# A change to a kernel

A Trainium2 kernel in Tile. Each change is traced through the code before it is run; then its result is given, and at the end why.

## The reference

~~~python
import math
import jax, jax.numpy as jnp
from jax import lax
import numpy as np
D_MODEL = 1024
BATCH = 1
SEQ = 2048
DEPTH = 1
CHUNK = 64
BAND_PREV = 8
BAND = (BAND_PREV + 1) * CHUNK
REL_CLIP = 256
N_REL = REL_CLIP + CHUNK
W_A = D_MODEL // 2
HEAD_A = 64
H_A = W_A // HEAD_A
W_B = D_MODEL // 2
HEAD_B = 64
H_B = W_B // HEAD_B
DECAY_LORA = 64
A_LORA = 64
GATE_LORA = 128
D_FF = 4 * D_MODEL
ATT_COLS = 3 * W_A
RWKV_COLS = 3 * W_B + DECAY_LORA + A_LORA + GATE_LORA
GATE_COLS = 2 * D_MODEL
IN_COLS = ATT_COLS + RWKV_COLS + GATE_COLS
RMS_EPS = 1e-6
GN_EPS = HEAD_B * 1e-5
NEG_INF = -1e30
kernel_name = "chunked_attn_rwkv7_gated_hybrid"
def rms_norm(x, g):
    xf = x.astype(jnp.float32)
    y = xf * lax.rsqrt(jnp.mean(xf * xf, axis=-1, keepdims=True) + RMS_EPS)
    return (y * g.astype(jnp.float32)).astype(x.dtype)
def chunk_band_attention(q, k, v, rel_bias):
    b, s, h, d = q.shape
    nc = s // CHUNK
    qc = q.reshape(b, nc, CHUNK, h, d)
    pad = ((0, 0), (BAND_PREV * CHUNK, 0), (0, 0), (0, 0))
    kp = jnp.pad(k, pad).reshape(b, nc + BAND_PREV, CHUNK, h, d)
    vp = jnp.pad(v, pad).reshape(b, nc + BAND_PREV, CHUNK, h, d)
    kb = jnp.concatenate([kp[:, o:o + nc] for o in range(BAND_PREV + 1)], axis=2)
    vb = jnp.concatenate([vp[:, o:o + nc] for o in range(BAND_PREV + 1)], axis=2)
    scores = jnp.einsum('bnqhd,bnkhd->bnhqk', qc, kb).astype(jnp.float32) * (d ** -0.5)
    qi = jnp.arange(CHUNK)[:, None]
    kj = jnp.arange(BAND)[None, :]
    dist = qi + BAND_PREV * CHUNK - kj
    idx = jnp.clip(dist, -(CHUNK - 1), REL_CLIP) + (CHUNK - 1)
    bias = rel_bias.astype(jnp.float32)[:, idx]
    valid = (jnp.arange(nc)[:, None] - BAND_PREV + kj // CHUNK) >= 0
    scores = jnp.where(valid[None, :, None, None, :], scores + bias[None, None], NEG_INF)
    p = jax.nn.softmax(scores, axis=-1)
    out = jnp.einsum('bnhqk,bnkhd->bnqhd', p.astype(vb.dtype), vb)
    return out.reshape(b, s, h * d)
def rwkv7_time_mix(p, shift_mu, w0, w2, a0, a2, g2, k_k, k_a, r_k, ln_x_w, ln_x_b):
    b, s, _ = p.shape
    prev = jnp.pad(p, ((0, 0), (1, 0), (0, 0)))[:, :-1]
    p = p + (prev - p) * shift_mu
    splits = [W_B, 2 * W_B, 3 * W_B, 3 * W_B + DECAY_LORA, 3 * W_B + DECAY_LORA + A_LORA]
    r, k, v, cw, ca, cg = jnp.split(p, splits, axis=-1)
    w_log = -jax.nn.softplus(-(w0 + jnp.tanh(cw) @ w2)) - 0.5
    decay = jnp.exp(-jnp.exp(w_log.astype(jnp.float32)))
    a = jax.nn.sigmoid(a0 + ca @ a2)
    g = jax.nn.sigmoid(cg) @ g2
    def heads(t):
        return t.reshape(b, s, H_B, HEAD_B).astype(jnp.float32)
    kk = heads(k * k_k)
    kk = kk / jnp.maximum(jnp.sqrt(jnp.sum(kk * kk, axis=-1, keepdims=True)), 1e-12)
    k = k * (1.0 + (a - 1.0) * k_a)
    r_h, k_h, v_h, a_h, w_h = heads(r), heads(k), heads(v), heads(a), heads(decay)
    def step(state, inp):
        r_t, w_t, k_t, v_t, aa_t, bb_t = inp
        sa = jnp.einsum('bhij,bhj->bhi', state, aa_t)
        state = (state * w_t[:, :, None, :] + sa[..., None] * bb_t[:, :, None, :]
                 + v_t[..., None] * k_t[:, :, None, :])
        y = jnp.einsum('bhij,bhj->bhi', state, r_t)
        return state, y
    xs = tuple(jnp.moveaxis(t, 1, 0) for t in (r_h, w_h, k_h, v_h, -kk, kk * a_h))
    init = jnp.zeros((b, H_B, HEAD_B, HEAD_B), jnp.float32)
    _, ys = lax.scan(step, init, xs)
    y = jnp.moveaxis(ys, 0, 1)
    mu = jnp.mean(y, axis=-1, keepdims=True)
    var = jnp.mean(jnp.square(y - mu), axis=-1, keepdims=True)
    yn = (y - mu) * lax.rsqrt(var + GN_EPS)
    gn_w = ln_x_w.reshape(H_B, HEAD_B).astype(jnp.float32)
    gn_b = ln_x_b.reshape(H_B, HEAD_B).astype(jnp.float32)
    yn = yn * gn_w + gn_b
    bonus = jnp.sum(r_h * k_h * r_k.astype(jnp.float32), axis=-1, keepdims=True) * v_h
    out = (yn + bonus) * heads(g)
    return out.reshape(b, s, W_B).astype(p.dtype)
def setup_inputs(seed: int = 0) -> dict:
    key = jax.random.key(seed)
    ks = jax.random.split(key, 24)
    L = DEPTH
    def nrm(k, shape, scale):
        return jax.random.normal(k, shape, jnp.float32) * scale
    return {
        "x": nrm(ks[0], (BATCH, SEQ, D_MODEL), 1.0),
        "pre_mix_g": 1.0 + nrm(ks[1], (L, D_MODEL), 0.05),
        "w_in": nrm(ks[2], (L, D_MODEL, IN_COLS), D_MODEL ** -0.5),
        "gate_bias": nrm(ks[3], (L, GATE_COLS), 0.1),
        "rel_bias": nrm(ks[4], (L, H_A, N_REL), 0.5),
        "shift_mu": jax.random.uniform(ks[5], (L, RWKV_COLS), jnp.float32),
        "w0": jax.random.uniform(ks[6], (L, W_B), jnp.float32, -5.0, 0.5),
        "w2": nrm(ks[7], (L, DECAY_LORA, W_B), 0.1),
        "a0": nrm(ks[8], (L, W_B), 0.1),
        "a2": nrm(ks[9], (L, A_LORA, W_B), A_LORA ** -0.5),
        "g2": nrm(ks[10], (L, GATE_LORA, W_B), GATE_LORA ** -0.5),
        "k_k": 0.85 + nrm(ks[11], (L, W_B), 0.05),
        "k_a": 1.0 + nrm(ks[12], (L, W_B), 0.05),
        "r_k": nrm(ks[13], (L, H_B, HEAD_B), 0.1),
        "ln_x_w": 1.0 + nrm(ks[14], (L, W_B), 0.05),
        "ln_x_b": nrm(ks[15], (L, W_B), 0.05),
        "proj_a": nrm(ks[16], (L, W_A, D_MODEL), W_A ** -0.5),
        "proj_b": nrm(ks[17], (L, W_B, D_MODEL), W_B ** -0.5),
        "w_out": nrm(ks[18], (L, D_MODEL, D_MODEL), D_MODEL ** -0.5),
        "post_mix_g": 1.0 + nrm(ks[19], (L, D_MODEL), 0.05),
        "pre_ffn_g": 1.0 + nrm(ks[20], (L, D_MODEL), 0.05),
        "w_up": nrm(ks[21], (L, D_MODEL, D_FF), D_MODEL ** -0.5),
        "w_down": nrm(ks[22], (L, D_FF, D_MODEL), D_FF ** -0.5),
        "post_ffn_g": 1.0 + nrm(ks[23], (L, D_MODEL), 0.05),
    }
def reference(x, pre_mix_g, w_in, gate_bias, rel_bias, shift_mu, w0, w2, a0, a2, g2,
              k_k, k_a, r_k, ln_x_w, ln_x_b, proj_a, proj_b, w_out, post_mix_g,
              pre_ffn_g, w_up, w_down, post_ffn_g):
    b, s, _ = x.shape
    for l in range(DEPTH):
        h = rms_norm(x, pre_mix_g[l])
        proj = h @ w_in[l]
        p_att = proj[..., :ATT_COLS]
        p_rwkv = proj[..., ATT_COLS:ATT_COLS + RWKV_COLS]
        p_gate = proj[..., ATT_COLS + RWKV_COLS:] + gate_bias[l]
        q, k, v = jnp.split(p_att, 3, axis=-1)
        shp = (b, s, H_A, HEAD_A)
        y_a = chunk_band_attention(q.reshape(shp), k.reshape(shp), v.reshape(shp), rel_bias[l])
        y_b = rwkv7_time_mix(p_rwkv, shift_mu[l], w0[l], w2[l], a0[l], a2[l], g2[l],
                             k_k[l], k_a[l], r_k[l], ln_x_w[l], ln_x_b[l])
        gate_a = jax.nn.sigmoid(p_gate[..., :D_MODEL])
        gate_b = jax.nn.sigmoid(p_gate[..., D_MODEL:])
        merged = gate_a * (y_a @ proj_a[l]) + gate_b * (y_b @ proj_b[l])
        x = x + rms_norm(merged @ w_out[l], post_mix_g[l])
        hf = rms_norm(x, pre_ffn_g[l])
        u = jnp.square(jax.nn.relu(hf @ w_up[l])) @ w_down[l]
        x = x + rms_norm(u, post_ffn_g[l])
    return x
_drawn_inputs = setup_inputs
def setup_inputs(seed=0):
    import zlib
    import numpy as np
    out = dict(_drawn_inputs(seed))
    spreads = {}
    factors = {}
    for name, (base, spread) in spreads.items():
        noise = np.random.default_rng([zlib.crc32(name.encode()), seed]).standard_normal(out[name].shape)
        drawn = base * np.exp(spread * noise) if base else spread * noise
        out[name] = __import__('jax').numpy.asarray(drawn.astype(out[name].dtype))
    for name, factor in factors.items():
        out[name] = (out[name] * factor).astype(out[name].dtype)
    return out
~~~

## The kernel

This version passes the check below. Parts that the changes do not touch are left out, as marked.

~~~python
import math
from contextlib import ExitStack
import concourse.bass as bass
import concourse.tile as tile
from concourse import mybir
from concourse.masks import make_identity
F32 = mybir.dt.float32
BF16 = mybir.dt.bfloat16
F32R = mybir.dt.float32r
AF = mybir.ActivationFunctionType
ALU = mybir.AluOpType
AX = mybir.AxisListType
PSUM = bass.MemoryType.PSUM
DRAM = bass.MemoryType.DRAM
P = 128
D = 1024
KB = D // P
FF = 4096
HW = 512
NP = 4
G = 512
GT = G // P
# ... lines 23 to 34 left out
def advance(steps, n=None):
    while n is None or n > 0:
        if next(steps, steps) is steps:
            return
        n = n and n - 1
class Block:
# ... lines 41 to 44 left out
    def wsplit(self, src, tag, k, n, raw_tag="raw", bufs=2):
# ... lines 46 to 48 left out
        nc.sync.dma_start(raw, src)
# ... lines 50 to 53 left out
    def split(self, hi, lo, src):
        self.nc.scalar.copy(hi, src)
        self.nc.vector.tensor_tensor(lo, src, hi.bitcast(F32), ALU.subtract)
# ... lines 57 to 64 left out
    def dense(self, col):
        wh, wl = self.wsplit(
            self.a["w_in"][:, col : col + P].rearrange("(k p) n -> p k n", p=P), "w", KB, P
        )
        ps = self.pd.tile([P, G], F32, tag="d", name="psd")
        self.mm = self.mm3(ps, [(wh[:, k], wl[:, k], self.h[0][:, k], self.h[1][:, k]) for k in range(KB)])
        return ps
    def rstd(self, pool, ssq, scale, eps, post=None):
        nc = self.nc
        v = pool.tile([P, 1], F32, tag="rs_v", bufs=4, name="rs_v")
        nc.gpsimd.tensor_scalar(v, ssq, scale, eps, ALU.mult, ALU.add)
# ... lines 76 to 82 left out
    def gain(self, pool, src, name, bufs=1):
        t = pool.tile([P, D], F32, tag="gain", bufs=bufs, name=name)
        self.nc.sync.dma_start(t, src[None, :].to_broadcast((P, D)))
        return t
    def transpose_split(self, pt, src, hi, lo, tok):
        nc = self.nc
        for h in range(2):
            ps = pt.tile([P, 4, P], F32, tag="tr", name="pstr")
            for j in range(4):
                k = h * 4 + j
                nc.tensor.transpose(ps[:, j], src[:, k * P : (k + 1) * P], self.ident)
            hv, lv = hi[:, h * 4 : h * 4 + 4, tok], lo[:, h * 4 : h * 4 + 4, tok]
            nc.scalar.copy(hv, ps)
            nc.vector.tensor_tensor(lv, ps, hv.bitcast(F32), ALU.subtract)
    def constants(self, ctx, mixing):
        tc, nc, a = self.tc, self.nc, self.a
        keep = ctx.enter_context(tc.tile_pool(name="const", bufs=1))
        cp = mixing.enter_context(tc.tile_pool(name="mconst", bufs=1, side="right"))
        dp = ctx.enter_context(tc.tile_pool(name="scratch", bufs=1, space=DRAM))
# ... lines 102 to 106 left out
        self.g2c = keep.tile([P, KB], F32, name="g2c")
# ... lines 108 to 119 left out
        nc.vector.scalar_tensor_tensor(
            self.cmat, self.bones, -1.0 / C, self.ident, op0=ALU.mult, op1=ALU.add
# ... lines 122 to 140 left out
        rows = [("gate_bias", 16), ("shift_mu", 14), ("w0", 4), ("a0", 4), ("k_k", 4),
                ("k_a", 4), ("r_k", 4), ("ln_x_w", 4), ("ln_x_b", 4), ("pre_ffn_g", 8)]
        nrow = sum(n for _, n in rows)
# ... lines 144 to 146 left out
        with tc.tile_pool(name="setup", bufs=1, side="right") as sp, \
             tc.tile_pool(name="setup_ps", bufs=1, space=PSUM, side="right") as pp:
            eye = sp.tile([2, 32, 16], F32, name="eye")
# ... lines 150 to 153 left out
            yield
            raw = sp.tile([nrow, P], F32, name="rows")
            at, off = 0, {}
            for name, n in rows:
# ... lines 158 to 161 left out
            for x in ("w2", "a2"):
                raw2.append(sp.tile([P, HW], F32, name="raw2"+x))
# ... lines 164 to 168 left out
            for par in range(2):
# ... lines 170 to 173 left out
                nc.vector.tensor_tensor(
                    self.wl[par][r], raw2[par][r], self.wh[par][r].bitcast(F32), ALU.subtract
                )
            self.build_bias(sp, dp)
            eyeb = sp.tile([2, 512], BF16, name="eyeb")
# ... lines 179 to 188 left out
        def derived(name, src, n, s1, s2=None):
            t = cp.tile([P, n], F32, name=name)
            if s2 is None:
                nc.vector.tensor_scalar(t, src, s1, None, ALU.mult)
            else:
                nc.vector.tensor_scalar(t, src, s1, s2, ALU.mult, ALU.add)
# ... lines 195 to 211 left out
        nc.vector.tensor_copy(self.g2c, view("pre_ffn_g", KB))
# ... lines 213 to 215 left out
        self.x1 = [dp.tile([G, D], F32, name=f"x1_{g}") for g in range(self.NG)]
        self.od = [[dp.tile([P, D], F32, name=f"od{g}_{t}") for t in range(GT)] for g in range(self.NG)]
        self.ht = [dp.tile([P, KB, G], F32, name=f"ht{g}") for g in range(self.NG)]
        self.xd = [[dp.tile([P, 2, G], F32, name=f"xd{q}_{i}") for i in range(FF // P // 4)] for q in range(7)]
        self.wd = [[dp.tile([P, 2, G], F32, name=f"wd{q}_{i}") for i in range(FF // P // 4)] for q in range(4)]
        self.td = [dp.tile([P, 4, KB // 2, G], F32, name=f"td{h}") for h in range(self.NG // 2)]
        self.gd = [dp.tile([P, G], F32, name=f"gd{i}") for i in range(2 * KB)]
        self.md = [dp.tile([P, G], F32, name=f"md{i}") for i in range(KB)]
        self.yd = [dp.tile([P, G], F32, name=f"yd{p}") for p in range(NP)]
        self.bvd = [dp.tile([P, G], F32, name=f"bvd{p}") for p in range(NP)]
    def alloc_h(self):
        hi = self.hp.tile([P, KB, G], F32R, tag="hh", name="hh")
        lo = self.hp.tile([P, KB, G], F32R, tag="hl", name="hl")
        return hi, lo
    def phase_norm(self, g, sp, pt, ahead=2):
        self.h = self.alloc_h()
        gt = self.gain(sp, self.a["pre_mix_g"], "g_pre", ahead if ahead == 2 else 1)
        for t in range(GT):
            x = sp.tile([P, D], F32, tag="x", bufs=ahead, name="x")
            self.nc.sync.dma_start(x, self.a["x"][g * G + t * P : g * G + (t + 1) * P])
            self.norm_tile(sp, pt, x, gt, *self.h, slice(t * P, (t + 1) * P), ahead)
            yield
    def norm_tile(self, sp, pt, x, gt, hi, lo, tok, ahead=2):
        nc = self.nc
        xn = sp.tile([P, D], F32, tag="xn", bufs=ahead, name="xn")
        ssq = sp.tile([P, 1], F32, tag="ssq", bufs=4, name="ssq")
        nc.scalar.activation(xn, x, AF.Square, accum_out=ssq)
        r = self.rstd(sp, ssq, 1.0 / D, RMS_EPS)
        nc.vector.scalar_tensor_tensor(xn, x, r, gt, op0=ALU.mult, op1=ALU.mult)
        self.transpose_split(pt, xn, hi, lo, tok)
    def mix(self, g, blk, out):
# ... lines 247 to 253 left out
        nc.vector.scalar_tensor_tensor(
            out, pr[:, 0:G], self.mu[:, blk : blk + 1], out, op0=ALU.mult, op1=ALU.add
# ... lines 256 to 258 left out
    def lora_wa(self, g):
        nc, lp = self.nc, self.lp
        rows = [slice(0, C), slice(C, P)]
# ... lines 262 to 265 left out
        for par in range(2):
            r, o = rows[par], rows[1 - par]
            t = lp.tile([P, G], F32R, tag="l" + "hl"[par], name="lora")
            nc.scalar.copy(t[r], lw[r])
            nc.vector.tensor_tensor(t[o], lw[r], t[r].bitcast(F32), ALU.subtract)
            self.lo.append(t)
# ... lines 272 to 277 left out
    def lora_g(self, g):
# ... lines 279 to 286 left out
        nc.vector.tensor_scalar(lg, lg, 1.0, 0.5, ALU.add, ALU.mult)
        self.lg = [lp.tile([P, G], F32R, tag="l" + x, name="lora_g") for x in "hl"]
        self.split(*self.lg, lg)
    def rwkv_pre(self, g, p, rp, NA, between=lambda: None):
# ... lines 291 to 307 left out
        nc.vector.tensor_scalar(tw, tw, -0.5 * DEC, -0.5 * DEC, ALU.mult, ALU.add)
        cum = tw
        nc.vector.tensor_tensor_scan(cum, self.reset, tw, 0.0, op0=ALU.mult, op1=ALU.add)
# ... lines 311 to 357 left out
        nc.vector.scalar_tensor_tensor(ta, ta, 1.0, k, op0=ALU.add, op1=ALU.mult)
# ... lines 359 to 379 left out
        for h in range(2):
            src = psv[h * C : h * C + C]
            nc.scalar.copy(SVv[C:P, h, :, 0], src[:, :, 0:C])
            nc.scalar.copy(SVv[0:C, h, :, 1], src[:, :, C:P])
# ... lines 384 to 400 left out
        for h in range(2):
            cs = slice(h * 4, h * 4 + 4)
            both = [self.pa.tile([P, 4, P], F32, tag="a", name="ps_A") for _ in range(2)]
            for j in range(4):
                c = h * 4 + j
                for par, psA in enumerate(both):
# ... lines 407 to 412 left out
            for par, psA in enumerate(both):
# ... lines 414 to 426 left out
    def rwkv_inverse(self, NA, rp):
# ... lines 428 to 435 left out
        for s in range(31):
# ... lines 437 to 444 left out
            nc.vector.tensor_tensor(X[:, s + 1 : 32, 0:m], X[:, s + 1 : 32, 0:m], t, ALU.add)
            yield
# ... lines 447 to 478 left out
    def rwkv_trans(self, p, R):
        nc, xp = self.nc, self.xp
        AR, SV, XT, BR = (R[x] for x in ("AR", "SV", "XT", "BR"))
        rows = [slice(0, C), slice(C, P)]
        halves = [slice(0, 4), slice(4, 8)]
        WA = xp.tile([P, NC, 2, C], F32, tag="WA", bufs=1, name="WA")
        for h, cs in enumerate(halves):
# ... lines 486 to 488 left out
            for par in range(2):
                nc.scalar.copy(WA[rows[par], cs, 0], ps[rows[par], :, par * C : par * C + C])
        ps = self.pa.tile([P, NC, C], F32, tag="a", name="ps_w")
        for c in range(NC):
            for par in range(2):
                ow = rows[1 - par]
                nc.tensor.matmul(ps[rows[par], c], AR[ow, c, par], SV[ow, c, par], start=True, stop=True)
        nc.scalar.copy(WA[:, :, 1], ps)
        yield
        GT = xp.tile([P, NC, C], F32, tag="GT", bufs=1, name="GT")
        for h, cs in enumerate(halves):
            ps = self.pa.tile([P, 4, 2, C], F32, tag="a", name="ps_ug")
            for j in range(4):
                c = h * 4 + j
                for par in range(2):
                    nc.tensor.matmul(ps[rows[par], j], XT[rows[par], c], WA[rows[par], c], start=True, stop=True)
            nc.scalar.copy(GT[:, cs], ps[:, :, 0])
            for par in range(2):
                nc.scalar.copy(SV[rows[par], cs, par], ps[rows[par], :, 1])
        yield
        TQ = xp.tile([P, NC, 2, C], F32, tag="TQ", name="TQ")
        for h, cs in enumerate(halves):
            ps = self.pa.tile([P, 4, 2, C], F32, tag="a", name="ps_tq")
            for j in range(4):
                c = h * 4 + j
                for par in range(2):
                    nc.tensor.matmul(
                        ps[rows[par], j], GT[rows[par], c], BR[rows[par], c, par], start=True, stop=True
                    )
            nc.vector.tensor_tensor(
                TQ[:, cs, 0], ps[:, :, 0], self.id64[:, None, :].to_broadcast((P, 4, C)), ALU.add
            )
            nc.vector.tensor_tensor(TQ[:, cs, 1], ps[:, :, 1], AR[:, cs, 2], ALU.add)
        yield
# ... lines 523 to 525 left out
        for c in range(NC):
            for par in range(2):
                nc.tensor.matmul(ps[rows[par], c], BR[:, c, par, 0], SV[:, c, par], start=True, stop=True)
        nc.vector.tensor_tensor(S0, ps, R["gC"][:, :, None].to_broadcast((P, NC, C)), ALU.mult)
        for c in range(NC):
            for par in range(2):
                nc.tensor.matmul(Y[rows[par], c], BR[:, c, par, 1], SV[:, c, par], start=c == 0, stop=False)
        R["TQ"], R["S0"] = TQ, S0
        R["ST"] = xp.tile([P, NC - 1, C], F32, tag="ST", name="ST")
    def rwkv_chunk(self, p, c, R):
# ... lines 536 to 539 left out
        rows = [slice(0, C), slice(C, P)]
        for r in rows:
            nc.tensor.matmul(ps[r], TQ[r, c, 0], S[r], start=True, stop=True)
        for r in rows:
            nc.tensor.matmul(Y[r, c], TQ[r, c, 1], S[r], start=False, stop=c == NC - 1)
        nc.vector.scalar_tensor_tensor(
            ST[:, c] if c < NC - 1 else self.st[p], ps, R["gC"][:, c : c + 1], R["S0"][:, c],
            op0=ALU.mult, op1=ALU.add,
        )
    def rwkv_post(self, p, R):
# ... lines 550 to 553 left out
        yq = self.tmp("yq").rearrange("p (c t) -> p c t", t=C)
        nc.scalar.activation(yq, Y, AF.Square)
        var = self.sp.tile([P, NC], F32, tag="var", bufs=2, name="var")
        nc.vector.tensor_reduce(var, yq, AX.X, ALU.add)
        nc.gpsimd.tensor_scalar(var, var, 1.0 / C, GN_EPS, ALU.mult, ALU.add)
        rs = self.sp.tile([P, NC], F32, tag="grs", bufs=2, name="grs")
        nc.gpsimd.tensor_tensor(rs, var, self.nhalf, ALU.pow)
        yn = self.tmp("yn").rearrange("p (c t) -> p c t", t=C)
        nc.vector.tensor_tensor(yn, Y, rs[:, :, None].to_broadcast((P, NC, C)), ALU.mult)
        yield
        yf = self.tmp("yf")
        yf3 = yf.rearrange("p (c t) -> p c t", t=C)
        for h in range(2):
            ps = self.pr.tile([C, 4, P], F32, tag="wus", name="ps_yt")
            for j in range(4):
                nc.tensor.transpose(ps[:, j], yn[:, h * 4 + j], self.ident)
            cs = slice(h * 4, h * 4 + 4)
            nc.scalar.activation(
                yf3[0:C, cs], ps[:, :, 0:C], AF.Identity, scale=self.gw[0:C, col], bias=self.gb[0:C, col]
            )
            nc.scalar.activation(
                yf3[C:P, cs], ps[:, :, C:P], AF.Identity, scale=self.gwo[:, col], bias=self.gbo[:, col]
# ... lines 576 to 582 stand in the diff
        nc.gpsimd.dma_start(self.yd[p], yf)
    def gate(self, i):
        nc = self.nc
        ps = self.dense(GATE0 + i * P)
# ... lines 587 to 593 stand in the diff
                return ctx.enter_context(tc.tile_pool(name=name, bufs=bufs, reuse_waits="tile", **kw))
            rp = pool("rw", 3)
            self.tp = pool("rwt", 9)
            self.ip = pool("rwi", 1)
            self.xp = pool("rwx", 2)
            self.lp = pool("rwl", 1)
            self.sp = pool("rws", 2)
            self.pa = pool("rwpa", 2, space=PSUM)
            self.pr = pool("rwpr", 2, space=PSUM)
            self.py = pool("rwpy", 2, space=PSUM)
            def pairs():
                return self.ip.tile([P, 2, NC, C], F32, tag="NA", name="NA")
            gates = iter(range(2 * KB))
            def gate(n=1):
                for i in range(n):
                    i = next(gates, None)
                    if i is not None:
                        self.gate(i)
            def places(plan, act):
                it = iter(plan)
                return lambda: act(next(it, 0))
            def rec_of(NA, Rs, b):
                self.rwkv_blocks(NA, Rs)
                yield
                for q in range(2):
                    yield from self.rwkv_trans(2 * b + q, Rs[q])
                    yield
                yield from self.recurrence(b, Rs)
            self.lora_wa(g)
            NA = pairs()
# ... lines 624 to 626 left out
            for _ in range(2):
                advance(inv, 8)
                gate()
            advance(inv, 6)
            self.lora_g(g)
            advance(inv)
            gate()
            rec = rec_of(NA, Rs, 0)
            NA = pairs()
            between = places(STEPS, lambda n: advance(rec, n))
            nxt = [self.rwkv_pre(g, 2 + q, rp, NA, between) for q in range(2)]
            inv = self.rwkv_inverse(NA, rp)
            for n in (1, 4):
                advance(rec, n)
                gate()
            advance(rec)
            post = [self.rwkv_post(q, Rs[q]) for q in range(2)]
            for p in post:
                advance(p, 1)
            for _ in range(3):
                advance(inv, 8)
                gate()
            advance(inv)
            for p in post:
# ... lines 651 to 669 stand in the diff
                self.rwkv_chunk(2 * b + q, c, Rs[q])
            yield
    def att_pair(self, g, p, beside):
        nc, ap = self.nc, self.ap
        rows = [slice(0, C), slice(C, P)]
        first, lastg = g == 0, g == self.NG - 1
        KK = ap.tile([P, 2, 2, G], F32R, tag="KK", name="KK")
        VV = ap.tile([P, 2, GT, 2, 2, C], F32R, tag="VV", name="VV")
        if not first:
            nc.sync.dma_start(KK[:, :, 0].bitcast(F32), self.kc[p])
            nc.sync.dma_start(VV[:, 0].bitcast(F32), self.vc[p])
        ps = self.dense(ATT0 + p * P)
        QA = ap.tile([P, 2, G], F32R, tag="QA", name="QA")
        QB = ap.tile([P, 2, G], F32R, tag="QB", name="QB")
        for par in range(2):
            rw, ow = rows[par], rows[1 - par]
            nc.scalar.activation(QA[rw, par], ps[rw], AF.Copy, scale=-0.125)
            nc.scalar.activation(QB[ow, par], ps[rw], AF.Copy, scale=-0.125)
            for dst in (QB[rw, par], QA[ow, par]):
                nc.vector.scalar_tensor_tensor(
                    dst, ps[rw], -0.125, QA[rw, par].bitcast(F32), op0=ALU.mult, op1=ALU.subtract
                )
        ps = self.dense(ATT0 + HW + p * P)
        for par in range(2):
            rw, ow = rows[par], rows[1 - par]
            nc.scalar.copy(KK[rw, par, 1], ps[rw])
            nc.vector.tensor_tensor(KK[ow, par, 1], ps[rw], KK[rw, par, 1].bitcast(F32), ALU.subtract)
# ... lines 697 to 703 left out
        for t in range(GT):
            nc.scalar.copy(VV[:, 1, t, :, 0], pv4[:, t])
            nc.vector.tensor_tensor(VV[:, 1, t, :, 1], pv4[:, t], VV[:, 1, t, :, 0].bitcast(F32), ALU.subtract)
# ... lines 707 to 710 left out
        advance(beside, 1)
# ... lines 712 to 714 left out
        for par in range(2):
# ... lines 716 to 718 left out
            for half in range(2):
                PTh, PTl = self.pts[self.npt % 2]
                self.npt += 1
                for b in range(2):
                    qb = half * 2 + b
# ... lines 724 to 730 left out
                    for lo_, w in ((0, h1), (h1, n - h1)):
                        if not w:
                            continue
                        for i, q in enumerate((QA, QB)):
# ... lines 735 to 740 left out
                    nc.vector.tensor_tensor_reduce(
                        sc[:, 0:n], bias[:, s0:640], pss[:, c0 : c0 + n], 1.0, 3.0e38,
                        ALU.add, ALU.min, mn,
# ... lines 744 to 756 left out
                    nc.vector.tensor_tensor(lv, pst[:, 0:nk], hv.bitcast(F32), ALU.subtract)
                kts = [kt for kt in range(6) if not first or half * 2 + kt >= GT]
                terms = [(x, kt) for x in (PTh, PTl) for kt in kts]
                for i, (x, kt) in enumerate(terms):
                    kb = half * 2 + kt
                    st = VV[:, kb // GT, kb % GT, par].rearrange("p s d -> p (s d)")
                    nc.tensor.matmul(pv[:, half], st, x[:, kt], start=i == 0, stop=i == len(terms) - 1)
# ... lines 764 to 766 left out
            nc.vector.tensor_tensor(ya[rows[par]], pvf[0:C], y2, ALU.add)
            if par == 0:
                advance(beside, 1)
    def finish(self, p):
# ... lines 771 to 773 left out
        ya, sm = self.unscaled.pop(p)
# ... lines 775 to 784 left out
    def build_bias(self, sp, dp):
# ... lines 786 to 788 left out
        ext = sp.tile([8, 768], F32, name="ext")
# ... lines 790 to 798 left out
    def load_bias(self, h):
        nc = self.nc
        t = self.ap.tile([P, 640], F32, tag="bias", name="bias")
        rows = self.skew[h][0 : P * 768].rearrange("(q m) -> q m", m=768)
        nc.sync.dma_start(t, rows[:, 127 : 127 + 640])
# ... lines 804 to 806 left out
    def phase_attention(self, g):
        tc, nc = self.tc, self.nc
        self.yctx = ExitStack()
        yp = self.yctx.enter_context(tc.tile_pool(name="ya", bufs=1, side="right", reuse_waits="tile"))
        self.ya = self.alloc_y(yp)
        self.bp = self.yctx.enter_context(tc.tile_pool(name="br", bufs=2, side="right", reuse_waits="tile"))
        with ExitStack() as ctx:
            e = ctx.enter_context
            self.ap = e(tc.tile_pool(name="at", bufs=2, reuse_waits="tile"))
            pp = e(tc.tile_pool(name="atp", bufs=1, reuse_waits="tile"))
            self.psc = e(tc.tile_pool(name="atps", bufs=1, space=PSUM, reuse_waits="tile"))
            self.pt = e(tc.tile_pool(name="atpt", bufs=1, space=PSUM, reuse_waits="tile"))
            self.pv = e(tc.tile_pool(name="atpv", bufs=2, space=PSUM, reuse_waits="tile"))
            self.pts, self.npt = [], 0
            for i in range(2):
# ... lines 822 to 825 left out
                self.pts.append(t)
# ... lines 827 to 831 left out
            )
            self.unscaled = {}
            beside = iter(())
            if g:
                beside = self.residual(
                    g - 1, pp, lambda: self.pd.tile([P, 4, P], F32, tag="d", name="ps_ht")
                )
            for p in range(NP):
                self.att_pair(g, p, beside)
            y = self.load_y()
            self.finish(NP - 1)
            for i in range(KB):
                nc.gpsimd.dma_start(self.md[i], self.branch(y, 1, i))
    def alloc_y(self, yp):
        return [yp.tile([P, NP, G], F32R, tag="y" + x, bufs=1, name="y" + x) for x in "hl"]
    def load_y(self):
        nc, ap = self.nc, self.ap
        hi, lo = [ap.tile([P, NP, G], F32R, tag=t, name="y" + x) for t, x in (("KK", "h"), ("VV", "l"))]
        for p in range(NP):
            y = ap.tile([P, G], F32, tag="y", bufs=1, name="yraw")
            nc.sync.dma_start(y, self.yd[p])
            self.split(hi[:, p], lo[:, p], y)
# ... lines 854 to 860 stand in the diff
        ps = self.pd.tile([P, G], F32, tag="d", name="ps_p")
        self.mm3(ps, [(wh[:, k], wl[:, k], y[0][:, k], y[1][:, k]) for k in range(NP)])
        nc.vector.scalar_tensor_tensor(t, t, 1.0, ps, op0=ALU.add, op1=ALU.mult)
        return t
    def phase_merge(self, g, o, sp, between):
        tc, nc, a = self.tc, self.nc, self.a
        with ExitStack() as ctx:
            e = ctx.enter_context
            cp = e(tc.tile_pool(name="mgc", bufs=1, reuse_waits="tile"))
            po = e(tc.tile_pool(name="mgpo", bufs=4, space=PSUM, reuse_waits="tile"))
            mh = cp.tile([P, KB, G], F32R, name="mh")
            ml = cp.tile([P, KB, G], F32R, name="ml")
            gp = self.gain(sp, a["post_mix_g"], "g_post", 2)
            for i in range(KB):
                mb = self.bp.tile([P, G], F32, tag="mb", bufs=3, name="mb")
                nc.sync.dma_start(mb, self.md[i])
                t = self.branch(self.ya, 0, i)
                nc.vector.tensor_tensor(t, t, mb, ALU.add)
                self.split(mh[:, i], ml[:, i], t)
            self.yctx.close()
            for n in range(2):
                ps = [po.tile([P, 512], F32, tag="o", name="ps_o") for _ in range(GT)]
                for k in range(KB):
                    wh, wl = self.wsplit(a["w_out"][k * P : (k + 1) * P, None, n * 512 : (n + 1) * 512], "w", 1, 512)
                    for t in range(GT):
                        ts = slice(t * P, (t + 1) * P)
                        for j, (l, r) in enumerate(((mh, wh), (mh, wl), (ml, wh))):
                            nc.tensor.matmul(
                                ps[t], l[:, k, ts], r[:, 0], start=k == 0 and j == 0, stop=k == KB - 1 and j == 2
                            )
                    if n == 1 and k % 2 == 0:
                        advance(between, 1)
                ns = slice(n * 512, (n + 1) * 512)
                for t in range(GT):
                    sq = sp.tile([P, 512], F32, tag="sqo", name="sqo")
                    nc.scalar.activation(sq, ps[t], AF.Square, accum_out=self.ssq[:, g, t, n : n + 1])
                    nc.vector.tensor_tensor(o[t][:, ns], ps[t], gp[:, ns], ALU.mult)
            advance(between)
    def residual(self, g, mp, bank):
        nc = self.nc
        for t in range(GT):
            ts = slice(t * P, (t + 1) * P)
            o = mp.tile([P, D], F32, tag="oq", bufs=1, name="o_prev")
            nc.sync.dma_start(o, self.od[g][t])
            x = mp.tile([P, D], F32, tag="xr", bufs=1, name="xr")
            nc.sync.dma_start(x, self.a["x"][g * G + t * P : g * G + (t + 1) * P])
            s = self.ssq[:, g, t]
            nc.gpsimd.tensor_tensor(s[:, 0:1], s[:, 0:1], s[:, 1:2], ALU.add)
            r = self.rstd(mp, s[:, 0:1], 0.25 / D, RMS_EPS, post=0.5)
            nc.vector.scalar_tensor_tensor(x, o, r, x, op0=ALU.mult, op1=ALU.add)
            nc.gpsimd.dma_start(self.x1[g][ts], x)
            ssq = mp.tile([P, 1], F32, tag="ssqo", bufs=4, name="ssq2")
            nc.scalar.activation(o, x, AF.Square, accum_out=ssq)
            r = self.rstd(mp, ssq, 1.0 / D, RMS_EPS)
            nc.scalar.activation(o, x, AF.Copy, scale=r)
            yield
            for h in range(2):
                ps = bank()
# ... lines 919 to 961 stand in the diff
    def first_half(self, g, bp):
        bh, bl = self.b1 = [bp.tile([P, KB, G], F32R, tag="b" + x, name="b" + x) for x in "hl"]
        for k in range(0, KB, 2):
            ks = slice(k, k + 2)
            self.nc.sync.dma_start(bl[:, ks].bitcast(F32), self.ht[g][:, ks])
            self.split_here(bh[:, ks], bl[:, ks])
            yield
    def phase_up(self, half, zp, rp, cb, pn, early):
        tc, nc, a = self.tc, self.nc, self.a
        KH = KB // 2
        lo4, hi4 = slice(0, KH), slice(KH, KB)
        with ExitStack() as ctx:
# ... lines 974 to 980 stand in the diff
            X = zp.tile([P, 7, G], F32, tag="z", name="X")
            T = {
                n: [tb.tile([P, KH, G], F32R, name=n + x) for x in "hl"] for n in ("t4", "b22", "t2", "t3", "t1")
            }
            def operands():
                td, g1 = self.td[half], self.ht[2 * half + 1]
                for n, src in (
                    ("t2", td[:, 3]), ("t3", td[:, 1]), ("t1", td[:, 0]), ("b22", g1[:, hi4]), ("t4", td[:, 2])
                ):
                    h, l = T[n]
                    for k in (0, 2):
                        ks = slice(k, k + 2)
                        nc.sync.dma_start(l[:, ks].bitcast(F32), src[:, ks])
                        self.split_here(h[:, ks], l[:, ks])
                        yield
            def product(l, r, pool, tag):
                ps = pool.tile([P, G], F32, tag=tag, name="ps_u")
                self.mm3(ps, [(l[0][:, k], l[1][:, k], r[0][:, k], r[1][:, k]) for k in range(KH)])
                return ps
            def load(fb):
                raw = rp.tile([P, KB, P], F32, tag="raw", name="wraw")
                nc.sync.dma_start(raw, a["w_up"][:, fb * P : (fb + 1) * P].rearrange("(k p) n -> p k n", p=P))
                return raw
            def parts(src, tag, n):
                hl = [sp.tile([P, n, P], F32R, tag=tag + x, name=tag + x) for x in "hl"]
                self.split(*hl, src)
                return [[x[:, i : i + KH] for x in hl] for i in range(0, n, KH)]
            def hidden(dst, src, x):
                nc.vector.tensor_tensor(dst, src, x, ALU.add)
                nc.scalar.activation(dst, dst, AF.Relu)
                nc.scalar.activation(dst, dst, AF.Square)
            def keep(q, i, src):
                nc.gpsimd.dma_start(self.xd[q][i // 2][:, i % 2], src)
            def first(i, src):
                x = cb.tile([P, G], F32, tag="c", name="x11")
                hidden(x, src, product(A12, B21, self.pd, "d"))
                keep(0, i, x)
                return x
            def sums(i, x):
                for o, l, r, op in ((3, X[:, 2], X[:, 1], ALU.add), (4, X[:, 3], x, ALU.subtract),
                                    (5, x, X[:, 2], ALU.subtract), (6, X[:, 0], X[:, 4], ALU.subtract)):
                    nc.vector.tensor_tensor(X[:, o], l, r, op)
                    keep(o, i, X[:, o])
            ops = operands()
            for i in range(early):
                A11, A12 = parts(load(2 * i), ("a1", "s12", "s3")[i % 3], KB)
                nc.scalar.copy(z[:, i], product(A11, B11, self.pd, "d"))
                first(i, z[:, i])
                advance(ops, 1 + i % 2)
            advance(ops)
            last = None
            for i in range(FF // P // 2):
                raw0, raw1 = load(2 * i), load(2 * i + 1)
# ... lines 1034 to 1037 left out
                if i >= early:
                    A11, A12 = parts(raw0, "a1", KB)
                s12 = up.tile([P, KB, P], F32, tag="s1", name="s12")
                s4 = up.tile([P, KH, P], F32, tag="s4", name="s4")
                nc.vector.tensor_tensor(s12[:, lo4], a21, a22, ALU.add)
                nc.vector.tensor_tensor(s12[:, hi4], s12[:, lo4], a11, ALU.subtract)
                S1, S2 = parts(s12, "s12", KB)
                nc.vector.tensor_tensor(a21, a11, a21, ALU.subtract)
                S3, A22 = parts(raw1, "s3", KB)
                nc.vector.tensor_tensor(s4, a12, s12[:, hi4], ALU.subtract)
                (S4,) = parts(s4, "s4", KH)
# ... lines 1049 to 1056 left out
                nc.vector.tensor_tensor(q, p1, product(S2, T["t2"], pn, "dn"), ALU.add)
                if last is not None:
                    sums(*last)
                nc.vector.tensor_tensor(w, q, product(S3, T["t3"], pn, "dn"), ALU.add)
# ... lines 1061 to 1063 left out
                nc.vector.tensor_tensor(q, q, ps, ALU.add)
# ... lines 1065 to 1068 left out
            sums(*last)
    def phase_down(self, half, zp, rp, cb, pn, beside_of):
        tc, nc, a = self.tc, self.nc, self.a
        NT, NF = 2 * GT, FF // P
        gs = (2 * half, 2 * half + 1)
        with ExitStack() as ctx:
            e = ctx.enter_context
            cp = e(tc.tile_pool(name="ffu", bufs=1, reuse_waits="tile"))
            bp = e(tc.tile_pool(name="ffb", bufs=2, side="right", reuse_waits="tile"))
            ring = e(tc.tile_pool(name="ring", bufs=2, side="right", reuse_waits="tile"))
            op = e(tc.tile_pool(name="ffo", bufs=2, side="right", reuse_waits="tile"))
            pt = e(tc.tile_pool(name="ffp", bufs=2, space=PSUM, reuse_waits="tile"))
            u = [cp.tile([P, D], F32, name=f"u{t}") for t in range(NT)]
            beside = beside_of(bp, pt)
            c0, c1 = slice(0, G), slice(G, D)
            wrows = a["w_down"].rearrange("(i j p) n -> j p i n", j=2, p=P)
# ... lines 1085 to 1089 left out
            def operands(s):
# ... lines 1091 to 1095 left out
                if isinstance(w, int):
                    nc.sync.dma_start(wr, self.wd[w][f])
# ... lines 1098 to 1106 left out
            def down(ps, t, ops, start, stop):
                n, end = 0, 6 * len(ops) - 1
                sl = slice(t * P, (t + 1) * P)
                for o in ops:
# ... lines 1111 to 1116 left out
            def gather(q, t, ps):
# ... lines 1118 to 1121 left out
                for dst, src in {
# ... lines 1123 to 1125 left out
                }[q]:
                    nc.vector.tensor_tensor(dst, src, ps, ALU.add)
            def final(t):
                th = t // GT
                g, ts = gs[th], slice((t % GT) * P, (t % GT + 1) * P)
                x = op.tile([P, D], F32, tag="x", name="x1r")
                nc.sync.dma_start(x, self.x1[g][ts])
                ssq = op.tile([P, 2], F32, tag="ssq", bufs=4, name="ssqu")
                for n in (1, 0):
# ... lines 1135 to 1138 left out
                    yield
                nc.gpsimd.tensor_tensor(ssq[:, 0:1], ssq[:, 0:1], ssq[:, 1:2], ALU.add)
                r = self.rstd(op, ssq[:, 0:1], 1.0 / D, RMS_EPS)
                for n in range(2):
                    ns = slice(n * G, (n + 1) * G)
                    nc.vector.scalar_tensor_tensor(
                        u[t][:, ns], u[t][:, ns], r, x[:, ns], op0=ALU.mult, op1=ALU.add
                    )
                nc.sync.dma_start(self.out[g * G + ts.start : g * G + ts.stop], u[t])
                yield
            NS = len(steps)
            held = [operands(0), operands(1)]
            ends = [final(t) for t in range(NT)]
            gt = None
            for s, (q, x, w, f) in enumerate(steps):
                if s + 2 < NS:
                    held.append(operands(s + 2))
                if f == 0:
                    ps = [bank() for t in range(GT)]
                if f < NF // 4 - 2:
                    o = [held.pop(0)]
                elif f == NF // 4 - 1:
                    o = [held.pop(0), held.pop(0)]
# ... lines 1162 to 1165 left out
                for t in range(GT):
                    down(ps[t], t, o, f == 0, f == NF // 4 - 1)
                    if f == NF // 4 - 1:
                        gather(q, t, ps[t])
                        if q == "4":
                            advance(ends[GT + t])
                        elif q == "3":
                            advance(ends[t], 1)
                        elif q == "2":
                            advance(ends[t])
                if f % 3 == 1 or f == NF // 4 - 1:
                    advance(beside, 1)
            advance(beside)
    def run(self):
        tc, e = self.tc, None
        with ExitStack() as ctx, ExitStack() as mixing:
            e = mixing.enter_context
            consts = self.constants(ctx, mixing)
            advance(consts, 1)
            self.pd = ctx.enter_context(tc.tile_pool(name="pd", bufs=2, space=PSUM))
            self.wp = e(tc.tile_pool(name="w", bufs=2))
            self.hp = e(tc.tile_pool(name="h", bufs=1))
            with tc.tile_pool(name="p0", bufs=2, reuse_waits="tile") as sp, \
                 tc.tile_pool(name="p0p", bufs=2, space=PSUM, reuse_waits="tile") as pt:
                advance(self.phase_norm(0, sp, pt, GT))
            advance(consts)
            sums = self.all_combinations()
            for g in range(self.NG):
                self.phase_rwkv(g, sums)
                self.phase_attention(g)
# ... lines 1196 to 1202 stand in the diff
            mixing.close()
            e = ctx.enter_context
            zp = e(tc.tile_pool(name="z", bufs=2, reuse_waits="tile"))
            bp = e(tc.tile_pool(name="b", bufs=1, reuse_waits="tile"))
            rp = e(tc.tile_pool(name="raw", bufs=4, side="right", reuse_waits="tile"))
            cb = e(tc.tile_pool(name="cb", bufs=3, side="right", reuse_waits="tile"))
            pn = e(tc.tile_pool(name="ffpd", bufs=4, space=PSUM, reuse_waits="tile"))
# ... lines 1210 to 1216 stand in the diff
            self.phase_down(0, zp, rp, cb, pn, beside)
            self.phase_up(1, zp, rp, cb, pn, 8)
            self.phase_down(1, zp, rp, cb, pn, lambda op, pt: iter(()))
_INS = [
    "x", "pre_mix_g", "w_in", "gate_bias", "rel_rev", "shift_mu", "w0", "w2", "a0", "a2", "g2",
    "k_k", "k_a", "r_k", "ln_x_w", "ln_x_b", "proj_a", "proj_b", "w_out", "post_mix_g",
    "pre_ffn_g", "w_up", "w_down", "post_ffn_g",
]
def layout(inputs):
    import numpy as np
    got = {}
    for name in _INS:
        v = np.asarray(inputs["rel_bias" if name == "rel_rev" else name])[0]
        if name == "rel_rev":
            v = v[:, ::-1]
        if name == "r_k":
            v = v.reshape(-1)
        got[name] = np.ascontiguousarray(v)
    return got
def kernel(**inputs):
    import concourse.bacc as bacc
    from concourse.bass_utils import run_bass_kernel_spmd
# ... lines 1239 to 1249 left out
~~~

## The check

Each version is built for the chip and then run in the instruction-level simulator with its race detector on. The run must end, and the outputs must be finite and agree with the reference within bounds. A version can fail by a data race, a semaphore race, a deadlock, NaN or inf, wrong values, a read of memory that it has not written, or a refusal by the build. The simulator fills memory that was never written with NaN and refuses most reads of bytes that still belong to an earlier tile. Tile gives a tile its slot at its first write; tiles of one tag take their slots in the order in which the code first writes them, while other ready work may be reordered; a deadlock over slots is found when the kernel is built. The race detector takes semaphore waits and drains, with what follows from them, as order. Queue order serves between TensorE's matmuls and transposes, except in the row-tile case below; on another engine it does not order a compute instruction's write after an earlier compute instruction's read, whatever the distance. It also counts as data races, when nothing orders them, two engines on one PSUM bank and 32-partition quadrant, reads included; two matmuls from different row tiles of one tiling mode into one bank and quadrant; and two Pool instructions in which different Q7 cores both read or both write the same 16 partitions, the cores being counted from each operand's start partition. A wait on an engine's compute instruction covers its earlier compute instructions. Most reads of SBUF or PSUM bytes last written under another tensor's name are refused, padding included.

## Change 1, to the kernel above

~~~diff
--- before.py
+++ after.py
@@ -576,7 +576,7 @@
             )
         bv = self.tmp("bv")
         nc.sync.dma_start(bv, self.bvd[p])
-        nc.vector.tensor_tensor(yf, yf, bv, ALU.add)
+        self.tc.keep_in_program_order(nc.vector.tensor_tensor(yf, yf, bv, ALU.add))
         ps = self.py.tile([P, G], F32, tag="y", name="ps_g")
         self.mm3(ps, [(*(x[:, pc] for x in self.g2), *self.lg)])
         nc.vector.tensor_tensor(yf, yf, ps, ALU.mult)
@@ -587,7 +587,7 @@
         t = self.sp.tile([P, G], F32, tag="gate", bufs=2, name="gate")
         nc.scalar.activation(t, ps, AF.Tanh, scale=0.5, bias=self.hgb[:, i : i + 1])
         nc.scalar.dma_start(self.gd[i], t)
-    def phase_rwkv(self, g, beside):
+    def phase_rwkv(self, g, quads):
         tc = self.tc
         with ExitStack() as ctx:
             def pool(name, bufs, **kw):
@@ -651,19 +651,25 @@
                 advance(p)
             gate()
             rec = rec_of(NA, nxt, 1)
-            for n in (4, 6, None):
-                advance(rec, n)
+            sums = self.in_turn(quads, 5)
+            advance(sums, 1)
+            for n in (4, 6, 9):
+                for _ in range(n):
+                    advance(rec, 1)
+                    advance(sums, 1)
                 gate()
-                advance(beside, 1)
+            advance(rec)
             for _ in range(2):
                 gate()
-                advance(beside, 1)
+                advance(sums, 2)
             post = [self.rwkv_post(2 + q, nxt[q]) for q in range(2)]
             for p in post:
                 advance(p, 1)
             gate(2 * KB)
             for p in post:
+                advance(sums, 2)
                 advance(p)
+            advance(sums)
     def recurrence(self, b, Rs):
         for c in range(NC):
             for q in range(2):
@@ -854,7 +860,7 @@
         return hi, lo
     def branch(self, y, br, i):
         nc, mp = self.nc, self.bp
-        t = mp.tile([P, G], F32, tag="th", bufs=4, name="th")
+        t = mp.tile([P, G], F32, tag="th", bufs=3, name="th")
         nc.sync.dma_start(t, self.gd[br * KB + i])
         w = self.a[("proj_a", "proj_b")[br]][:, i * P : (i + 1) * P]
         wh, wl = self.wsplit(w.rearrange("(k p) n -> p k n", p=P), "w", NP, P)
@@ -919,43 +925,64 @@
                 for j in range(4):
                     k = h * 4 + j
                     nc.tensor.transpose(ps[:, j], o[:, k * P : (k + 1) * P], self.ident)
-                f = mp.tile([P, 4, P], F32, tag="hf", bufs=1, name="hf")
+                f = mp.tile([P, 4, P], F32, tag="hf", bufs=2, name="hf")
                 g2 = self.g2c[:, h * 4 : h * 4 + 4, None].to_broadcast((P, 4, P))
                 nc.vector.tensor_tensor(f, ps, g2, ALU.mult)
                 nc.gpsimd.dma_start(self.ht[g][:, h * 4 : h * 4 + 4, ts], f)
             yield
-    def combine(self, b):
-        for o, x, y in ((0, 1, 0), (1, 3, 1), (3, 3, 0), (2, 2, 3)):
-            self.nc.vector.tensor_tensor(b[o], b[x], b[y], ALU.subtract)
+    def combine(self, b, load, store):
+        nc = self.nc
+        for i in range(4):
+            load(i, b[i])
+        yield
+        for n, (o, x, y) in enumerate(((0, 1, 0), (1, 3, 1), (3, 3, 0), (2, 2, 3))):
+            self.tc.keep_in_program_order(nc.vector.tensor_tensor(b[o], b[x], b[y], ALU.subtract))
+            if n < 3:
+                yield
+        for i in range(4):
+            store(i, b[i])
+        yield
+    def combinations(self, half, quad):
+        dma = self.nc.gpsimd.dma_start
+        KH = KB // 2
+        g0, g1 = (self.ht[2 * half + i] for i in range(2))
+        for k in range(KH):
+            src = (g0[:, k], g1[:, k], g0[:, KH + k], g1[:, KH + k])
+            yield self.combine(
+                quad(), lambda i, t, src=src: dma(t, src[i]), lambda i, t, k=k: dma(self.td[half][:, i, k], t)
+            )
+    def down_combinations(self, quad):
+        dma = self.nc.gpsimd.dma_start
+        rows = self.a["w_down"].rearrange("(i j p) (h n) -> i j h p n", j=2, p=P, h=2)
+        for i in range(FF // P // 2):
+            yield self.combine(
+                quad(), lambda c, t, i=i: dma(t, rows[i, c // 2, c % 2]),
+                lambda c, t, i=i: dma(self.wd[c][i // 2][:, i % 2], t)
+            )
     def all_combinations(self):
         def quad():
             return [self.tmp("cmb") for _ in range(4)]
-        yield from self.down_combinations(range(FF // P // 2), quad)
-        yield from self.combinations(0, quad, self.nc.gpsimd)
-    def combinations(self, half, quad, queue):
-        nc = self.nc
-        KH = KB // 2
-        g0, g1 = (self.ht[2 * half + i] for i in range(2))
-        for k in range(KH):
-            b = quad()
-            for i, src in enumerate((g0[:, k], g1[:, k], g0[:, KH + k], g1[:, KH + k])):
-                nc.sync.dma_start(b[i], src)
-            self.combine(b)
-            for i in range(4):
-                queue.dma_start(self.td[half][:, i, k], b[i])
-            yield
-    def down_combinations(self, pairs, quad):
-        nc = self.nc
-        for i in pairs:
-            b = quad()
-            for j in range(2):
-                f = 2 * i + j
-                for h in range(2):
-                    nc.sync.dma_start(b[2 * j + h], self.a["w_down"][f * P : (f + 1) * P, h * G : (h + 1) * G])
-            self.combine(b)
-            for q in range(4):
-                nc.gpsimd.dma_start(self.wd[q][i // 2][:, i % 2], b[q])
-            yield
+        yield from self.down_combinations(quad)
+        yield from self.combinations(0, quad)
+    def in_turn(self, quads, n):
+        held = []
+        def load():
+            nonlocal n
+            if n:
+                n -= 1
+                held.append(next(quads))
+                advance(held[-1], 1)
+        load()
+        load()
+        yield
+        yield
+        yield
+        while held:
+            q = held.pop(0)
+            for _ in range(4):
+                advance(q, 1)
+                yield
+            load()
     def split_here(self, hi, lo):
         self.nc.scalar.copy(hi, lo.bitcast(F32))
         self.nc.vector.tensor_tensor(lo, lo.bitcast(F32), hi.bitcast(F32), ALU.subtract)
@@ -974,7 +1001,7 @@
             e = ctx.enter_context
             tb = e(tc.tile_pool(name="ht", bufs=1, reuse_waits="tile"))
             up = e(tc.tile_pool(name="up", bufs=1, reuse_waits="tile"))
-            sp = e(tc.tile_pool(name="ops", bufs=1, reuse_waits="tile"))
+            sp = e(tc.tile_pool(name="ops", bufs=1, side="right", reuse_waits="tile"))
             bh, bl = self.b1
             B11, B21 = (bh[:, lo4], bl[:, lo4]), (bh[:, hi4], bl[:, hi4])
             z = zp.tile([P, early, G], F32, tag="z", name="z")
@@ -1196,7 +1223,8 @@
                 with ExitStack() as c:
                     sp = c.enter_context(tc.tile_pool(name="p0", bufs=2, reuse_waits="tile"))
                     pt = c.enter_context(tc.tile_pool(name="p0p", bufs=2, space=PSUM, reuse_waits="tile"))
-                    o = [sp.tile([P, D], F32, tag="o", bufs=GT, name=f"o{t}") for t in range(GT)]
+                    op = c.enter_context(tc.tile_pool(name="mo", bufs=1, reuse_waits="tile"))
+                    o = [op.tile([P, D], F32, name=f"o{t}") for t in range(GT)]
                     self.phase_merge(g, o, sp, self.phase_norm(g + 1, sp, pt) if g + 1 < self.NG else iter(()))
                     for t in range(GT):
                         self.nc.gpsimd.dma_start(self.od[g][t], o[t])
@@ -1210,7 +1238,11 @@
             self.nbank = 0
             def beside(op, pt):
                 yield from self.residual(3, op, lambda: pt.tile([P, 4, P], F32, tag="tr", name="ps_ht"))
-                yield from self.combinations(1, lambda: [op.tile([P, G], F32, tag=f"cmb{i}", bufs=1, name="cmb") for i in range(4)], self.nc.gpsimd)
+                for q in self.combinations(1, lambda: [op.tile([P, G], F32, tag=f"cmb{i}", bufs=1, name="cmb") for i in range(4)]):
+                    advance(q, 1)
+                    yield
+                    advance(q)
+                    yield
                 yield from self.first_half(2, bp)
             advance(self.first_half(0, bp))
             self.phase_up(0, zp, rp, cb, pn, 8)
~~~

### Trace

1. The diff, in order.
 - `rwkv_post`: the add of `bv` is wrapped in `keep_in_program_order`.
 - `phase_rwkv`: parameter `beside` becomes `quads`. `in_turn(quads, 5)` is stepped beside `rec`, which now runs in single steps (4, 6, 9, then the rest). Pool `rwt` (9 bufs) is touched.
 - `branch`: tag `th` goes from 4 to 3 bufs.
 - `residual`: tag `hf` goes from 1 to 2 bufs.
 - `combine` becomes a generator of load, four subtractions and stores. `combinations` and `down_combinations` yield such generators, and their loads move from the sync queue to gpsimd. `in_turn` is new.
 - `phase_up`: pool `ops` moves to the right side.
 - `run`: the `o` tiles move to a new pool `mo`. `beside` steps each quad in two parts.

2. Are there as many quads as `in_turn` asks for? `down_combinations` yields `FF // P // 2` = 16 and `combinations(0, quad)` yields `KH` = 4, so 20. There are 2048/512 = 4 groups taking `n` = 5 each, also 20. `next(quads)` inside `in_turn` never meets an exhausted generator. The old code advanced `beside` 3 + 2 = 5 times a group, the same share.

3. Steps of `in_turn`. One quad yields after its loads, after subtractions 0, 1 and 2, and after subtraction 3 with the stores. The load takes one advance and the rest takes four.
 - Advance 1 loads quads 0 and 1; advances 2 and 3 are bare yields.
 - Quad 0 works at 4 to 7. At advance 8 `load()` brings in quad 2, then quad 1 works at 8 to 11.
 - Quad 3 loads at 12, quad 4 at 16. Quad 4 works at 20 to 23, and 24 ends the generator.
 - The caller makes 1 + 19 + 4 = 24 advances before `post` is built. The later `advance(sums, 2)` and `advance(sums)` find nothing, because `next(steps, steps) is steps` returns.

4. Can 9 slots deadlock? The body of `tmp` is left out; it is taken to draw one tag from `self.tp`. At advance 1 eight tiles are written. Every earlier tmp user printed has been emitted whole: the first pair's posts ended with `advance(p)`, including `dma_start(self.yd[p], yf)`. Those slots free without anything later.
 At advance 8, quad 1 holds 4, and quad 2's 4 first writes need 5 free slots at most, which quad 0's already emitted stores release. The middle trip at 12 is the same one quad on. During these advances `rwkv_trans` takes `WA`, `GT`, `TQ` and `ST` from `xp`, and `gate` takes `self.sp`. The lines that allocate `S0`, and `rwkv_blocks`, are left out, so a tmp held there cannot be checked. The `post` tiles `yq` and `yn` come after all five quads. No printed user needs a tenth slot before an earlier one is released.

5. Could the ordered instructions or the Pool queue make a cycle? Going by its name, `keep_in_program_order` is taken to keep the wrapped subtractions and the `yf` add in their written place. The vector instructions written before each one depend only on still earlier instructions, so that order agrees with dependencies. On the Pool queue, the loads of quad 2 follow quad 0's stores in the code, and those stores wait for quad 0's subtractions, also earlier. The written order is one valid execution. The definition of `keep_in_program_order` is not printed and the Trainium skill does not say what it is; only its name and its argument, the returned instruction, can be judged.

6. Is the data the same? `rows` splits [4096, 1024] into i = 16, j = 2, h = 2, p = 128, n = 512. `rows[i, c // 2, c % 2]` gives rows (2i + j)·128 onward and columns h·512 onward, which are the old `b[2 * j + h]` sources. The stores go to `wd[c][i // 2][:, i % 2]` and `td[half][:, i, k]`, as before. The lambdas bind `src`, `k` and `i` by default arguments, so two quads in flight keep their own indices. The subtraction list is unchanged.

7. Is `ht` written before it is read? Quads 16 to 19 fall in group 3's `phase_rwkv` and read `ht[0]` and `ht[1]`. `residual(0)` runs in `phase_attention(1)` and `residual(1)` in `phase_attention(2)`. Each is stepped 8 times (4 pairs × 2) against its 8 yields, so all stores have been emitted. The loads now share the gpsimd queue with those stores. The Trainium skill's DMA page says one queue does not order a DMA that reads what another writes and that the completion semaphore must be waited for; the tracked tiles `ht` and `td` give Tile that dependency. The kind of DMA is legal: no transpose, F32 to F32.

8. `beside` in `run`: per quad, load, yield, then subtractions and stores, yield. The tags `cmb0` to `cmb3` have one buf. The next quad's `tile()` and load come after `advance(q)` has emitted the previous stores, so no slot is asked for while its release is unwritten. `ht[3]` comes from `residual(3)`, which is exhausted first. Any remaining yields are drained by `advance(beside)` before `phase_up(1)` reads `td[1]`.

9. Smaller buffers. `th`: `branch` makes one `t`, whose last reader (the `md` store, or `split`) is emitted before the next call, so 3 slots suffice. `hf`: 2 slots only loosen a wait.

10. Pool `mo`, bufs=1: could four `o` tiles share one slot and stall? They have separate names and no tag, the form of `u = [cp.tile([P, D], F32, name=f"u{t}")...]`, where eight tiles are alive together in a bufs=1 pool: `final(t)` later reads each. So each name has its own slot. `mo` is entered last in its stack and is still open at the `od` stores.

11. Space. Attention gains 2 KiB in `atp` and loses 2 KiB in `br`. `mo` carries the 16 KiB that left `p0`. `ops` changes sides with the same size, and nests inside `raw` and `cb`. `phase_down` gains 2 KiB of `hf`; the lines that draw tiles from `ring` are left out, so no total can be formed. PSUM allocations are untouched.

12. Weighing. No printed line yields a race or stale data; every new access is to a tracked tile. The riskiest is the load of two quads into 8 of 9 `rwt` slots. The pop order in `in_turn` (`q = held.pop(0)`, four advances, then `load()`) closes it on the printed lines, with the hidden `S0` allocation and the unprinted `keep_in_program_order` as residual risk. The forecast is a pass.

Verdict before the run: it passes the check (chance of passing: 82 in 100).

### Result

The version passed the check.

## Why change 1 passed

A near version produced NaN or inf:

~~~text
NonfiniteError: td0_435 has 65536 nan elements, 50%
~~~

From that version to this one:

~~~diff
--- before.py
+++ after.py
@@ -950,5 +950,5 @@
             src = (g0[:, k], g1[:, k], g0[:, KH + k], g1[:, KH + k])
             yield self.combine(
-                quad(), lambda i, t: dma(t, src[i]), lambda i, t: dma(self.td[half][:, i, k], t)
+                quad(), lambda i, t, src=src: dma(t, src[i]), lambda i, t, k=k: dma(self.td[half][:, i, k], t)
             )
     def down_combinations(self, quad):
@@ -957,5 +957,6 @@
         for i in range(FF // P // 2):
             yield self.combine(
-                quad(), lambda c, t: dma(t, rows[i, c // 2, c % 2]), lambda c, t: dma(self.wd[c][i // 2][:, i % 2], t)
+                quad(), lambda c, t, i=i: dma(t, rows[i, c // 2, c % 2]),
+                lambda c, t, i=i: dma(self.wd[c][i // 2][:, i % 2], t)
             )
     def all_combinations(self):
~~~

The place that could most easily break is the delayed store. `in_turn` holds two quads, so `next(quads)` moves the producing loop on before the older quad stores. A Python closure reads a loop variable when called. The defaults `src=src`, `k=k` and `i=i` fix each quad's indices when its lambdas are made.

Without them, quad k=0 loads correctly at once, but k is already 1 when it stores. Its results go to `self.td[half][:, i, 1]`, and later quads shift likewise; the last two both store at k=3. Column 0 of `td[0]` is never written.

The message fits. `operands()` in `phase_up` reads `src[:, ks]` with two columns: 128·2·512 = 131072 elements. One unwritten column is 65536, 50%, under the name `td0`. That the read is this one is likely; the message names only the tile.

By the same count the late `i` would leave `wd` slots 0, 5 and 10 unwritten (not run separately). The deciding rule is Python's closure binding, seen in the code; the check's NaN fill makes the gap visible.

On a chip. No chip run of this version is shown, and a pass in the simulator leaves that open.

The trace in hindsight. The deciding step is 6: "The lambdas bind `src`, `k` and `i` by default arguments, so two quads in flight keep their own indices"; the near run confirms it.

Step 4 is loose, though its bound holds, in "quad 2's 4 first writes need 5 free slots at most": four writes need four slots, the ninth plus three of quad 0's.

Step 12 is false in "every new access is to a tracked tile": the `down_combinations` loads read the input `w_down`.

Steps 4 and 5 rested on what is not printed: the body of `tmp`, the `S0` allocation, `rwkv_blocks` and the definition of `keep_in_program_order`. The pass settles for the simulator that none of them deadlocks or races. Step 11 formed no total for `phase_down`; the build found space.

To carry over. When a loop that ran each body at once becomes a producer of generators or lambdas of which several are held, check which loop variables the delayed loads and stores read, and that each is bound when the lambda is made.
